# A change to a kernel

A Trainium2 kernel in Tile for eight cores. Each change is traced through the code before it is run; then its result is given, and at the end why.

## The inputs

From the reference program:

~~~python
D_MODEL = 1024
BATCH = 1
SEQ = 256
DEPTH = 2
N_MIXERS = 2
N_META = 16
N_HEADS = 16
QK_NOPE_DIM = 64
QK_ROPE_DIM = 32
QK_HEAD_DIM = QK_NOPE_DIM + QK_ROPE_DIM
V_HEAD_DIM = 64
Q_LORA_RANK = 384
KV_LORA_RANK = 256
ROPE_THETA = 10000.0
Q_BLOCK = 128
POOL_WINDOWS = (2, 4, 8, 16)
N_POOL_GROUPS = len(POOL_WINDOWS)
POOL_GROUP_DIM = D_MODEL // N_POOL_GROUPS
D_FF = 2816
CONV_WIDTH = 3
NORM_EPS = 1e-6
N_MLA_LAYERS = len(range(0, DEPTH, N_MIXERS))
N_POOL_LAYERS = DEPTH - N_MLA_LAYERS
DEPTH_2 = 1
GLA_HEADS = 4
GLA_DK = 64
GLA_DV = 128
GLA_QK_DIM = GLA_HEADS * GLA_DK
GLA_V_DIM = GLA_HEADS * GLA_DV
GATE_RANK = 16
GATE_NORMALIZER = 16.0
CHUNK = 64
CONV_DIM = 512
IN_SPLITS = (GLA_QK_DIM, GLA_QK_DIM, GLA_V_DIM, GLA_V_DIM, GATE_RANK, CONV_DIM, CONV_DIM, CONV_DIM)
IN_DIM = sum(IN_SPLITS)
MIX_DIM = GLA_V_DIM + CONV_DIM
FFN_HIDDEN = int(math.ceil(8 * D_MODEL / 3 / 256) * 256)
PLE_DIM = 256
_drawn_inputs = setup_float32
def setup_float32(seed=0):
    out = dict(first_inputs(seed))
    for name, value in second_inputs(seed + 1).items():
        if name != "x":
            out[name + "_2"] = value
    return out
def setup_float32(seed=0):
    import zlib
    import numpy as np
    out = dict(_drawn_inputs(seed))
    spreads = {}
    factors = {'ffn_conv_b': 4.541, 'b_gate_2': 7.221, 'gn_g_2': 7.096, 'ln2_g_2': 3.187, 'ln3_g_2': 8.0}
    for name, (base, spread) in spreads.items():
        noise = np.random.default_rng([zlib.crc32(name.encode()), seed]).standard_normal(out[name].shape)
        drawn = base * np.exp(spread * noise) if base else spread * noise
        out[name] = __import__('jax').numpy.asarray(drawn.astype(out[name].dtype))
    for name, factor in factors.items():
        out[name] = (out[name] * factor).astype(out[name].dtype)
    return out
def setup_inputs():
    return {k: jnp.asarray(v).astype(jnp.bfloat16) for k, v in setup_float32(0).items()}
~~~

## The kernel

This version passes the check below. Parts that the changes do not touch are left out, as marked.

~~~python
import math
import contextlib
import numpy as np
import ml_dtypes
from concourse import mybir
import concourse.bass as bass
AF = mybir.ActivationFunctionType
OP = mybir.AluOpType
AX = mybir.AxisListType
BF = mybir.dt.bfloat16
F32 = mybir.dt.float32
STAGE = ''
EPS = 1e-6
GROUPS = [list(range(8))]
ALL = ("core_a", "core_b", "hbm")
def input_shard_spec():
    return {
        "mla_w_uq": (None, None, ALL),
        "mla_w_ukv": (None, None, ALL),
        "ffn_w_down": (None, ALL, None),
        "w_down_2": (None, ALL, None),
        "p_2": (None, None, ALL, None),
    }
def _consts():
    eye = np.eye(128, dtype=np.float32)
    q = np.arange(128)
    mask = np.where(q[:, None] >= q[None, :], 0.0, -1e30).astype(np.float32)
    qsum = (q[:, None] % 32 == q[None, :] % 32).astype(np.float32)
# ... lines 29 to 34 stand in the diff
    inv = 1.0 / (np.float32(10000.0) ** (np.arange(0, 32, 2, dtype=np.float32) / np.float32(32)))
    ang = np.arange(272, dtype=np.float32)[:, None] * inv[None, :]
    c, s = np.cos(ang).T, np.sin(ang).T
# ... lines 38 to 59 stand in the diff
def kernel(tc, ins, outs):
    with contextlib.ExitStack() as es:
        es.enter_context(tc.manual_schedule(engines={
            mybir.EngineType.PE, mybir.EngineType.Pool, mybir.EngineType.DVE, mybir.EngineType.Activation}))
        try:
            _body(tc, ins, outs, es)
        except Done:
            pass
def _body(tc, ins, outs, es):
    nc = tc.nc
    V, A, G, PE, SP = nc.vector, nc.scalar, nc.gpsimd, nc.tensor, nc.sync
    out = outs[0]
    sb = es.enter_context(tc.sbuf_pool(name="sb", bufs=1))
    ps = es.enter_context(tc.psum_pool(name="ps", bufs=1))
    def T(shape, dt, name, bufs=None, tag=None):
        kw = {}
        if bufs:
            kw["bufs"] = bufs
        if tag:
            kw["tag"] = tag
        return sb.tile(shape, dt, name=name, **kw)
    def acc(name, shape=(128, 512), dt=F32):
        return ps.tile(list(shape), dt, name=name, tag="acc", bufs=7)
    sm = acc
    warm_ps = ps.tile([128, 256], F32, name="warm_ps", tag="warm", bufs=1)
    warm_sb = T([128, 256], BF, "warm_sb")
    V.memset(warm_sb[:], 0.0)
    def warm(n, after=None):
        for _ in range(n):
            i = PE.matmul(warm_ps[:, :], warm_sb[:, 0:128], warm_sb[:], start=True, stop=True)
            if after is not None:
                tc.add_manual_dep(i.ins, after.ins.name,
                                  mybir.DependencyInfo(mybir.DependencyClass.NoSync, mybir.DependencyReason.DATA),
                                  reason="warm")
# ... lines 94 to 103 left out
        SP.dma_start(out=out[0, 0:p, 0:min(n, 1024)], in_=t[:, 0:min(n, 1024)])
        if n > 1024:
            SP.dma_start(out=out[0, 128:128 + p, 0:n - 1024], in_=t[:, 1024:n])
        raise Done()
    def mm(o, l, r, start=True, stop=True):
        return PE.matmul(o, l, r, start=start, stop=stop)
    def bkt(ap, n):
        return ap.unsqueeze(2).to_broadcast([ap.shape[0], ap.shape[1], n])
    def btok(ap, k):
        return ap.unsqueeze(1).to_broadcast([ap.shape[0], k, ap.shape[1]])
    cb_np, tab_np, cf_np, pc_np = _consts()
    cb_d = nc.inline_tensor(cb_np, name="cb_d")
    tab_d = nc.inline_tensor(tab_np, name="tab_d")
    cf_d = nc.inline_tensor(cf_np, name="cf_d")
    pc_d = nc.inline_tensor(pc_np, name="pc_d")
    kp_ = "l (k p) -> (l k) p"
    ones = T([128, 128], BF, "ones")
# ... lines 121 to 144 stand in the diff
    G.dma_start(out=gm[3:5], in_=ins["mla_kv_norm"].rearrange(kp_, p=128))
    ga = T([128, 128], BF, "ga")
    gc_ = T([128, 128], BF, "gc_")
    V.memset(ga[:], 0.0)
# ... lines 149 to 156 stand in the diff
    SP.dma_start(out=ukv[:], in_=ins["mla_w_ukv"][0].rearrange("(k p) c -> p k c", p=128))
# ... lines 158 to 175 stand in the diff
        h64 = (pid_s // 2) * 64
        par64 = (pid_s % 2) * 64
        SP.dma_start(out=gc_[64:72], in_=ins["pool_scale"].rearrange(kp_, p=128))
        SP.dma_start(out=gc_[72:80], in_=ins["ln1_g_2"].rearrange(kp_, p=128))
        SP.dma_start(out=gc_[80:88], in_=ins["ln2_g_2"].rearrange(kp_, p=128))
        SP.dma_start(out=gc_[88:96], in_=ins["ln3_g_2"].rearrange(kp_, p=128))
        SP.dma_start(out=gc_[101:104, 64:128], in_=ins["conv_w_2"][0, :, bass.ds(pid_s * 64, 64)])
        SP.dma_start(out=gc_[104:105, 0:64], in_=ins["b_gate_2"][:, bass.ds(h64, 64)])
        SP.dma_start(out=gc_[104:105, 64:128], in_=ins["b_gate_2"][:, bass.ds(h64, 64)])
        SP.dma_start(out=gc_[105:106, 0:64], in_=ins["gn_g_2"][:, bass.ds(par64, 64)])
    def load_up(src, name):
        t = T([128, 8, 704], BF, name, tag="wu", bufs=2)
        d = []
        for h in range(2):
            d.append(SP.dma_start(out=t[:, :, 352 * h:352 * h + 352],
                                  in_=src[:, bass.ds(pid * 352 + 2816 * h, 352)].rearrange("(k p) c -> p k c", p=128)))
        return t, d
    def load_down(src, name):
        t = T([128, 3, 1024], BF, name, tag="wdn", bufs=2)
        d = [SP.dma_start(out=t[:, 0:2], in_=src[0:256].rearrange("(k p) c -> p k c", p=128)),
             SP.dma_start(out=t[0:96, 2], in_=src[256:352])]
# ... lines 197 to 213 stand in the diff
    qsum, sgn = cft[:, 0:128], cft[:, 128:129]
    late4 = []
    late5 = []
    wi = T([128, 8, 640], BF, "wi")
    V.memset(wi[:, :, 272:320], 0.0)
    def wcol(dst, off, n):
        late2.append(SP.dma_start(out=wi[:, :, dst:dst + n],
                                  in_=ins["w_in_2"][0][:, off if isinstance(off, slice) else bass.ds(off, n)].rearrange("(k p) c -> p k c", p=128)))
    wcol(0, h64, 64)
    wcol(64, h64 + 256, 64)
    wcol(128, pid * 64 + 1024, 64)
    wcol(192, pid * 64 + 2064, 64)
    wcol(256, slice(1536, 1552), 16)
    wcol(320, pid * 64 + 1552, 64)
# ... lines 228 to 231 left out
    for j in range(2):
        late2.append(SP.dma_start(out=wgu[:, 64 * j:64 * j + 64], in_=ins["w_gate_up_2"][0, :, bass.ds(h64, 64)]))
    wout = T([128, 8, 1024], BF, "wout", tag="wo", bufs=1)
    late3.append(SP.dma_start(out=wout[0:64], in_=ins["w_out_2"][0, 0:512].rearrange("(k p) c -> p k c", p=64)))
    late3.append(SP.dma_start(out=wout[64:128], in_=ins["w_out_2"][0, 512:1024].rearrange("(k p) c -> p k c", p=64)))
    wu[2], d = load_up(ins["w_gate_upffn_2"][0], "wu2")
    late4 += d
    wdn[2], d = load_down(ins["w_down_2"][0], "wdn2")
    late4 += d
    wpg = T([128, 8, 1024], BF, "wpg", tag="wdg", bufs=1)
    late5.append(SP.dma_start(out=wpg[:], in_=ins["w_ple_gate_2"][0].rearrange("(k p) c -> p k c", p=128)))
    wpp = T([128, 2, 1024], BF, "wpp")
    late3.append(SP.dma_start(out=wpp[:], in_=ins["w_ple_proj_2"][0].rearrange("(k p) c -> p k c", p=128)))
    pt = T([32, 256], BF, "pt")
    late3.append(SP.dma_start(out=pt[:], in_=ins["p_2"][0, 0]))
    lnf = T([128, 256], BF, "lnf")
    for q in range(4):
        late3.append(SP.dma_start(out=lnf[32 * q:32 * q + 32],
                                  in_=ins["lnf_g_2"][256 * q:256 * q + 256].unsqueeze(0).partition_broadcast(32)))
    epst = T([128, 1], F32, "epst")
    V.memset(epst[:], EPS)
    gbt = T([128, 3, 16], F32, "gbt")
    V.memset(gbt[:], 0.0)
    warm(14)
    gnm = T([128, 16], F32, "gnm")
    g_mixpre = [gnm[:, 0:8], gnm[:, 8:16]]
    def rstd_from(ss, n, width, name, parts=128, out=None, sub=None):
        l = T([parts, width], F32, name + "_l", tag="rs_l", bufs=2)
        A.activation(l[:], ss, AF.Ln, scale=1.0 / n, bias=epst[0:parts])
        if out is not None:
            A.activation(out, l[:] if sub is None else l[:, sub], AF.Exp, scale=-0.5)
            return out
# ... lines 264 to 286 stand in the diff
    V.memset(osend[:, 0, 0:1], 0.0)
# ... lines 288 to 406 stand in the diff
    rsum = T([128, 6], F32, "rsum")
    pts = T([128, 2, 656], BF, "pts", tag="usb", bufs=1)
    sA = acc("sA", (128, 2, 160))
    sB = []
    for h in range(2):
        b = acc(f"sB{h}", (128, 272))
        mm(b[:, 0:256], qsb[:, h, 144:272], ksb[:, h, 16:272], True, False)
        mm(b[:, 128:256], ident, maskn, False, True)
        mm(b[:, 256:272], qsb[:, h, 144:272], ksb[:, h, 0:16])
        sB.append(b)
        mm(sA[:, h, 0:128], qsb[:, h, 16:144], ksb[:, h, 16:144], True, False)
        mm(sA[:, h, 0:128], ident, maskn, False, True)
        mm(sA[:, h, 128:144], qsb[:, h, 16:144], ksb[:, h, 0:16])
        mm(sA[:, h, 144:160], qsb[:, h, 0:128], ksb[:, h, 0:16], True, False)
        mm(sA[:, h, 144:160], ident, maskn[:, 0:16], False, True)
    def mx(c, src):
        V.tensor_reduce(nm[:, c:c + 1], src, axis=AX.X, op=OP.max, negate=True)
    def ex(c, dst, src):
        A.activation(dst, src, AF.Exp, bias=nm[:, c:c + 1], accum_out=rsum[:, c:c + 1])
# ... lines 426 to 432 stand in the diff
        mx(4 + h, sA[:, h, 144:160])
# ... lines 434 to 445 stand in the diff
        norm(2 + h, pB[:, h, 0:272])
        norm(h, pA[:, h, 0:144])
        norm(4 + h, pM[:, h, 0:16])
        t = acc(f"ptp{h}", (128, 656), BF)
        pt_.append(t)
        PE.transpose(t[:, 128:256], pB[:, h, 0:128], ident)
        PE.transpose(t[:, 256:384], pB[:, h, 128:256], ident)
        PE.transpose(t[:, 528:656], pB[:, h, 256:384], ident)
        PE.transpose(t[:, 0:128], pA[:, h, 0:128], ident)
        PE.transpose(t[:, 384:512], pM[:, h], ident)
        PE.transpose(t[:, 400:528], pA[:, h, 128:256], ident)
    op_ = [acc(f"op{h}", (128, 272)) for h in range(2)]
    for h in range(2):
        V.tensor_copy(pts[:, h, 0:384], pt_[h][:, 0:384])
        A.copy(pts[:, h, 384:656], pt_[h][:, 384:656])
        po = op_[h][64 * h:64 * h + 64]
        mm(po[:, :], vsb[:, 2, h], pts[:, h, 384:656], True, False)
        mm(po[:, 16:272], vsb[:, 0, h], pts[:, h, 0:256], False, False)
        mm(po[:, 144:272], vsb[:, 1, h], pts[:, h, 256:384], False, True)
    def windows(dst0, dst, src, eng):
        (eng.copy if eng is A else eng.tensor_copy)(dst0, src[:, 0:48])
        base = src[:, 31:80]
        win = bass.AP(base.tensor, base.offset, [list(base.ap[0]), [32, 7], [1, 49]])
        (eng.copy if eng is A else eng.tensor_copy)(dst, win)
    def a2a(dst, src, stream):
        with tc.collective(replica_groups=GROUPS, shared_outs=[dst[:]], sems=1, stream=stream) as cc:
            (recv,) = cc.sems
            inc = cc.remote_dma_broadcast_einops(dst[:], src[:], remote_sem=recv, rearrange="R p S f -> S p R f")
            cc.wait_inc(recv, inc, acquire=[dst[:]])
            return cc
    def ag(dst, src, stream):
        with tc.collective(replica_groups=GROUPS, shared_outs=[dst[:]], sems=1, stream=stream) as cc:
            (recv,) = cc.sems
# ... lines 479 to 497 stand in the diff
    gn = T([128, 128], F32, "gn")
    gp = sm("gp", (128, 128), BF)
    PE.transpose(gp[:, :], ga[:, :], ident)
    V.tensor_copy(gn[:], gp[:])
    g_mixpost = [gn[:, 16:24], gn[:, 24:32]]
    g_ffnpre = [gn[:, 32:40], gn[:, 40:48]]
    g_ffnpost = [gn[:, 48:56], gn[:, 56:64]]
    gg1 = T([128, 8], F32, "gg1")
    V.tensor_tensor(gg1[:], g_mixpost[0], g_ffnpre[0], op=OP.mult)
    w34p, w34, w34a = (bass.ds(p * 2 + 1, 34) for p in (pid_p, pid_v, pid_a))
    xg = T([128, 8, 34], F32, "xg")
    G.tensor_tensor(xg[:], xw[:, :, w34p], bkt(g_ffnpre[0], 34), op=OP.mult)
    FT = ((0, 128), (128, 128), (256, 96))
    for i, (c0, n) in enumerate(FT):
        gp2 = sm(f"gp2{i}", (128, 16), BF)
        PE.transpose(gp2[0:n, :], gb[:, c0:c0 + n], ident[0:16, 0:16])
# ... lines 514 to 516 left out
    dgl = [None, None]
    def build_dg(l):
        dg = dgl[l] = T([128, 2, 3, 3, 128], BF, f"dg{l}", tag="dg", bufs=1)
        for hf in range(2):
            for i, (c0, n) in enumerate(FT):
                for j in range(3):
                    c = l * 6 + j * 2 + hf
                    if l == 0 and j == 2:
                        A.activation(dg[0:n, hf, i, j, 0:n], ident[0:n, 0:n], AF.Copy, scale=gbt[0:n, i, c:c + 1])
                    else:
                        V.tensor_scalar(dg[0:n, hf, i, j, 0:n], ident[0:n, 0:n], gbt[0:n, i, c:c + 1], None, op0=OP.mult)
    build_dg(0)
    warm(16)
    mo = [acc(f"mo{h}", (128, 4, 49)) for h in range(2)]
# ... lines 531 to 536 stand in the diff
        sq = T([128, 8, n], BF, name + "sq", tag="pn_sq", bufs=2)
        ss = sm(name + "ss", (128, n))
        for h in range(2):
            A.activation(sq[:, 4 * h:4 * h + 4], y[h][:, :, :] if isinstance(y, list) else y[:, 4 * h:4 * h + 4], AF.Square)
        for k in range(8):
            mm(ss[:, :], ones[:] if gss is None else gss[:, k], sq[:, k], k == 0, k == 7)
        if col:
            cs = sm(name + "cs", (128, 1))
            for k in range(8):
                mm(cs[0:n, :], sq[:, k], ones[:, 0:1], k == 0, k == 7)
            V.tensor_copy(s11[:], cs[0:n, :])
        return ss
    s11 = T([49, 1], F32, "s11")
    def scaled(y, n, g, name):
        yg = T([128, 8, n], F32, name, tag="pn_yg", bufs=3)
        if isinstance(y, list):
            for h in range(2):
                V.tensor_tensor(yg[:, 4 * h:4 * h + 4], y[h], bkt(g[:, 4 * h:4 * h + 4], n), op=OP.mult)
        else:
            V.tensor_tensor(yg[:], y, bkt(g, n), op=OP.mult)
        return yg
    def mul_add(yg, r, base, out):
        V.tensor_tensor(yg[:], yg[:], btok(r, 8), op=OP.mult)
        V.tensor_tensor(out, yg[:], base, op=OP.add)
# ... lines 561 to 564 left out
    def ag2(hall, hs, hs_fn, rall, rs_fn):
        flat = "p r k t -> p r (k t)"
        with tc.collective(replica_groups=GROUPS, shared_outs=[hall[0][:], hall[1][:], rall[:]], sems=3, stream="s") as cc:
            inc = []
            for h in range(2):
                hs_fn(h)
                inc.append(cc.remote_dma_broadcast_einops(
                    hall[h][:].rearrange(flat), hs[:, 4 * h:4 * h + 4].rearrange("p k t -> p (k t)"),
                    remote_sem=cc.sems[h], repeat="R p f -> S p R f"))
            row = rs_fn()
            inc.append(cc.remote_dma_broadcast_einops(rall[:], row[:], remote_sem=cc.sems[2], repeat="R p f -> S p R f"))
            for i, t in enumerate((hall[0], hall[1], rall)):
                cc.wait_inc(cc.sems[i], inc[i], acquire=[t[:]])
    def mul_add_half(yg, r, base, out):
        def fn(h):
            ks = [slice(0, 4), slice(4, 8)]
            if h == 0:
                for k in ks:
                    V.tensor_tensor(yg[:, k], yg[:, k], btok(r, 4), op=OP.mult)
            V.tensor_tensor(out[:, ks[h]], yg[:, ks[h]], base[:, ks[h]], op=OP.add)
# ... lines 585 to 588 left out
    r = rstd_from(ss[:, :], 1024, 49, "b1")
    hs1 = T([128, 8, 34], BF, "hs1")
    h1 = T([128, 8, 49], F32, "h1")
    warm(24)
    def rs1():
        mul_add(y1, r[:], xw[:], h1[:])
        ss = square_sum(h1[:], 49, "c1", None, True)
        warm(3)
        row = T([128, 34], F32, "row1")
        rstd_from(ss[:, :], 1024, 49, "c1", out=row[:], sub=w34a)
# ... lines 599 to 603 left out
    h1b = T([128, 8, 49], BF, "h1b", tag="qsb", bufs=1)
    G.tensor_copy(h1b[:], h1[:])
    gn2 = T([128, 128], F32, "gn2")
    gp = sm("gpc", (128, 128), BF)
    PE.transpose(gp[:, :], gc_[:, :], ident)
# ... lines 609 to 619 left out
    for k in range(8):
        G.tensor_scalar(gss[:, k], ones[:], sc2[:, k:k + 1], None, op0=OP.mult)
    def silu_parts(x, n, w, name, bias=None):
        e = T([128, w], F32, name + "e", tag="si_e", bufs=2)
        if bias is None:
            A.activation(e[0:n], x, AF.Exp, scale=-1.0)
        else:
            A.activation(e[0:n], x, AF.Exp, scale=-1.0, bias=bias)
        l = T([128, w], F32, name + "l", tag="si_l", bufs=2)
        A.activation(l[0:n], e[0:n], AF.Ln, bias=1.0)
        s = T([128, w], F32, name + "s", tag="si_s", bufs=3)
        A.activation(s[0:n], l[0:n], AF.Exp, scale=-1.0)
# ... lines 632 to 634 left out
    def conv_ffn(hall, rall, l, slots, send, recv, gate, behind):
        w, wd = wu[l], wdn[l]
# ... lines 637 to 645 left out
        def up(i, hf, ks=range(8)):
            c0, n = FT[i]
            if (i, hf) not in us:
                us[i, hf] = acc(f"u{l}{i}{hf}", (128, 272))
            u = us[i, hf]
            for k in ks:
                t, kk = kt_(hall, k)
                ii = mm(u[0:n, :], w[:, k, 352 * hf + c0:352 * hf + c0 + n], t[:, :, kk, :], k == 0, k == 7)
# ... lines 654 to 659 left out
        def conv(i, hf):
            c0, n = FT[i]
            u = usb[0:n, hf, i]
            cs[i, hf] = c = acc(f"c{l}{i}{hf}", (128, nout))
# ... lines 664 to 671 left out
        def gate_(i):
            n = FT[i][1]
            sl[i] = T([128, nout], BF, f"sl{l}{i}", tag="si_o", bufs=3)
            V.scalar_tensor_tensor(sl[i][0:n], cs[i, 0][0:n, :], gbt[0:n, i, 12 + 2 * l:13 + 2 * l], sg[i][0:n],
                                   op0=OP.add, op1=OP.mult)
        def val(i):
            n = FT[i][1]
            V.scalar_tensor_tensor(act[0:n, i, o1:o1 + nout], cs[i, 1][0:n, :], gbt[0:n, i, 13 + 2 * l:14 + 2 * l], sl[i][0:n],
                                   op0=OP.add, op1=OP.mult)
        for ks in (range(4), range(4, 8)):
            up(0, 0, ks)
            up(1, 0, ks)
# ... lines 684 to 707 left out
    def down(act, l, nout, send, recv, slots, middle=None, behind=None, before=None):
        w = wdn[l]
        ds_ = {}
        flat = "p r k t -> p r (k t)"
        def part(f, i):
            c0, n = FT[i]
            if i == 0:
                ds_[f] = acc(f"d{l}{f}", (128, nout))
            mm(ds_[f][:, :], w[0:n, i, 128 * f:128 * f + 128], act[0:n, i, 0:nout], i == 0, i == 2)
            if i == 2:
# ... lines 718 to 720 left out
                if slots:
                    (A.copy if eng is A else V.tensor_copy)(t[:, :, ff, :], d[:, :].rearrange("p (r t) -> p r t", r=8))
                else:
                    b0 = d[:, 0:273]
                    win = bass.AP(b0.tensor, b0.offset, [list(b0.ap[0]), [32, 8], [1, 49]])
                    (A.copy if eng is A else V.tensor_copy)(t[:, :, ff, :], win)
        with tc.collective(replica_groups=GROUPS, shared_outs=[recv[0][:], recv[1][:]], sems=2, stream="s") as cc:
            def bc(h):
                return cc.remote_dma_broadcast_einops(recv[h][:].rearrange(flat), send[h][:].rearrange(flat),
                                                      remote_sem=cc.sems[h], rearrange="R p S f -> S p R f")
# ... lines 731 to 742 left out
            inc = [bc(0)]
# ... lines 744 to 746 left out
            inc.append(bc(1))
            if behind:
                behind()
            for h in range(2):
                cc.wait_inc(cc.sems[h], inc[h], acquire=[recv[h][:]])
    def rs_sum(recv, n, name, gate=None):
        f = [acc(f"{name}{h}", (128, 4, n)) for h in range(2)]
        for h in range(2):
            for r in range(8):
                i = mm(f[h][:, :, :], ident, recv[h][:, r], r == 0, r == 7)
# ... lines 757 to 761 left out
    z1 = T([49, 1024], BF, "z1", tag="tr_sq", bufs=1)
    def mixer(x, ks, zp):
        for g in ks:
            for k in range(2):
                mm(zp[0:49, 256 * (g % 2):256 * (g % 2) + 256], x[:, 2 * g + k], wg[:, g, k], k == 0, k == 1)
    def behind1():
        wgv = wg[:].rearrange("p g k c -> p (g k) c")
        for k in range(8):
            if k % 2:
                A.activation(wgv[:, k], wgv[:, k], AF.Copy, scale=g_mixpre[1][:, k:k + 1])
            else:
                V.tensor_scalar(wgv[:, k], wgv[:, k], g_mixpre[1][:, k:k + 1], None, op0=OP.mult)
        warm(8)
        for h in range(2):
            zp = acc(f"zp1{h}", (128, 512))
# ... lines 777 to 779 left out
            else:
                A.copy(z1[:, 0:512], zp[0:49, :])
        warm(4)
    conv_ffn(hall, rall, 0, False, fsend, frecv, lambda i: gate_loads(late, i), behind1)
    f1 = rs_sum(frecv, 49, "f1", lambda i: gate_loads(late2, i))
# ... lines 785 to 787 left out
    pq = T([128, 2, 8, 49], BF, "pq", tag="cn", bufs=1)
    yg = T([128, 8, 49], F32, "y1b", tag="pn_yg", bufs=3)
    for h in range(2):
        A.activation(sqf[:, H[h]], f1[h][:, :, :], AF.Square)
        V.tensor_tensor(yb[:, H[h]], f1[h][:, :, :], bkt(g_ffnpost[0][:, H[h]], 49), op=OP.mult)
        V.tensor_tensor(pq[:, 0, H[h]], yb[:, H[h]], h1b[:, H[h]], op=OP.mult)
        V.tensor_tensor(pq[:, 1, H[h]], yb[:, H[h]], yb[:, H[h]], op=OP.mult)
    for h in range(2):
        V.tensor_tensor(yg[:, H[h]], f1[h][:, :, :], bkt(g_ffnpost[0][:, H[h]], 49), op=OP.mult)
    z2 = T([49, 1024], BF, "z2", tag="usb", bufs=1)
    zp2 = [acc(f"zp2{h}", (128, 512)) for h in range(2)]
    mixer(yb, (0, 1), zp2[0])
    cc3 = sm("cc3", (128, 3))
    for k in range(8):
        mm(cc3[0:49, 0:1], sqf[:, k], ones[:, 0:1], k == 0, k == 7)
    ssr = sm("ssr", (128, 49))
    for k in range(8):
        mm(ssr[:, :], ones[:], sqf[:, k], k == 0, k == 7)
    rc = rstd_from(cc3[0:49, 0:1], 1024, 1, "rc", parts=49)
    rrow = rstd_from(ssr[:, :], 1024, 49, "b2")
    h2 = T([128, 8, 49], F32, "h2", tag="h2", bufs=1)
    G.tensor_tensor(yg[:], yg[:], btok(rrow[:], 8), op=OP.mult)
    G.tensor_tensor(h2[:], yg[:], h1[:], op=OP.add)
    mixer(yb, (2, 3), zp2[1])
    for j in range(2):
        for k in range(8):
            mm(cc3[0:49, 1 + j:2 + j], pq[:, j, k], ones[:, 0:1], k == 0, k == 7)
    ee_ = T([49, 2], F32, "ee_")
    V.tensor_scalar(ee_[:, 0:1], cc3[0:49, 2:3], rc[:], None, op0=OP.mult)
    V.scalar_tensor_tensor(ee_[:, 0:1], cc3[0:49, 1:2], 2.0, ee_[:, 0:1], op0=OP.mult, op1=OP.add)
    V.scalar_tensor_tensor(ee_[:, 0:1], ee_[:, 0:1], rc[:], s11[:], op0=OP.mult, op1=OP.add)
    q_ = rstd_from(ee_[:, 0:1], 1024, 1, "prs", parts=49)
    V.tensor_copy(z2[:, 0:512], zp2[0][0:49, :])
    A.copy(z2[:, 512:1024], zp2[1][0:49, :])
    pm2 = T([49, 2, 4, 34], BF, "pm2")
    V.tensor_scalar(pm2[:, 0], pmat[0:49], q_[:], None, op0=OP.mult)
    V.tensor_scalar(pm2[:, 1], pmat[0:49], q_[:], rc[:], op0=OP.mult, op1=OP.mult)
    dump('h2', h2[:], 392)
    warm(6)
    yp = acc("yp", (128, 8, 34))
# ... lines 828 to 831 left out
    G.tensor_tensor(hg2[:], h2[:, :, 15:49], bkt(g_ffnpre[1], 34), op=OP.mult)
    ss = square_sum(yp[:, :, :], 34, "b3", gss)
    warm(26)
    y2 = scaled(yp[:, :, :], 34, gg2[:], "y2b")
    y1 = scaled(yp[:, :, :], 34, gpp[:], "y1c")
    r = rstd_from(ss[:, :], 1024, 34, "b3")
    hs2 = T([128, 8, 34], BF, "hs2")
    h3 = T([128, 8, 34], F32, "h3")
    def rs2():
        mul_add(y1, r[:], h2[:, :, 15:49], h3[:])
        ss = square_sum(h3[:], 34, "c2")
        warm(4)
        row = T([128, 34], F32, "row2")
        rstd_from(ss[:, :], 1024, 34, "c2", out=row[:])
# ... lines 846 to 883 left out
    def proj(name, c0, p=None, ks=range(8)):
        if p is None:
            p = acc(name, (128, 256))
        for k in ks:
            t, kk = kt_(hall3, k)
            i_ = mm(p[:, :], wi[:, k, c0:c0 + 128], t[:, :, kk, :], k == 0, k == 7)
        return p, i_
    pe_, _ = proj("pe", 256, None, range(4))
    pa, _ = proj("pa", 0, None, range(4))
    _, i_ = proj("pe", 256, pe_, range(4, 8))
# ... lines 894 to 901 left out
    pc, _ = proj("pc", 128)
    pv, _ = proj("pv", 384)
    pd, _ = proj("pd", 448)
# ... lines 905 to 913 left out
    bc = T([128, 256], F32, "bc", tag="f32s", bufs=12)
# ... lines 915 to 1009 left out
    def up3(i, hf, ks=range(8)):
        c0, n = FT[i]
# ... lines 1012 to 1031 left out
        for ks in (range(4), range(4, 8)):
# ... lines 1033 to 1118 left out
    with tc.collective(replica_groups=GROUPS, shared_outs=[oall[q] for q in qs], sems=4, stream="s") as cc:
        incs = []
        for h in range(4):
            incs.append(cc.remote_dma_broadcast_einops(oall[qs[h]], oq[qs[h]], remote_sem=cc.sems[h], repeat="R p f -> S p R f"))
        for h in range(4):
            cc.wait_inc(cc.sems[h], incs[h], acquire=[oall[qs[h]]])
# ... lines 1125 to 1127 left out
~~~

## The check

Each version is built for the chip and then run in the instruction-level simulator with its race detector on. The run must end, and the outputs must be finite and agree with the reference within bounds. A version can fail by a data race, a semaphore race, a deadlock, NaN or inf, wrong values, a read of memory that it has not written, or a refusal by the build. The simulator fills memory that was never written with NaN and refuses most reads of bytes that still belong to an earlier tile. Tile gives a tile its slot at its first write; tiles of one tag take their slots in the order in which the code first writes them, while other ready work may be reordered; a deadlock over slots is found when the kernel is built.

## Change 1, to the kernel above

~~~diff
--- before.py
+++ after.py
@@ -29,6 +29,7 @@
     m64 = (q[:, None] <= q[None, :]).astype(np.float32)
     kd = qsum.copy()
     kd[0:64] = 0.0
+    kd[:, 0:64] = 0.0
     cb = np.concatenate([eye, mask, kd, m64, np.ones((128, 128), np.float32), m64], axis=1).astype(ml_dtypes.bfloat16)
     sgn = np.where(q < 64, 1.0 / 16, -1.0 / 16).astype(np.float32)[:, None]
     tab = np.ones((128, 272), np.float32)
@@ -38,22 +39,24 @@
     tab[64:80], tab[80:96] = c, c
     tab[96:112], tab[112:128] = -s, s
     cf = np.concatenate([qsum, sgn], axis=1).astype(np.float32)
-    sel = np.zeros((8, 128, 3, 49), np.float32)
+    sel = np.zeros((8, 128, 49), np.float32)
     pm = np.zeros((8, 128, 4, 34), np.float32)
     for r in range(8):
         for j in range(49):
             t = 32 * r - 1 + j
-            if t >= 16:
-                sel[r, (t - 16) % 128, (t - 16) // 128, j] = 1.0
+            if t >= 32 * r + 16:
+                sel[r, t - 32 * r, j] = 1.0
+            elif t >= 16:
+                sel[r, 48 + t - 16 - 32 * (r - 1), j] = 1.0
             elif t >= 0:
-                sel[r, t, 2, j] = 1.0
+                sel[r, t, j] = 1.0
         for g, w in enumerate((2, 4, 8, 16)):
             for j in range(34):
                 t = 32 * r + 14 + j
                 for u in range(max(0, t - w + 1), t + 1):
                     pm[r, u - 32 * r + 1, g, j] = 1.0 / min(t + 1, w)
                 pm[r, j + 15, g, j] -= 1.0
-    pc = np.concatenate([sel.reshape(8, 128, 147), pm.reshape(8, 128, 136)], axis=2).astype(ml_dtypes.bfloat16)
+    pc = np.concatenate([sel, pm.reshape(8, 128, 136)], axis=2).astype(ml_dtypes.bfloat16)
     return cb, tab.astype(np.float32), cf, pc
 class Done(Exception):
     pass
@@ -121,24 +124,25 @@
     V.memset(ones[:], 1.0)
     gm = T([128, 128], BF, "gm")
     V.memset(gm[:], 0.0)
-    xt = T([128, 3, 1024], BF, "xt")
-    for p0 in (32, 64, 96):
-        V.memset(xt[p0:p0 + 32, 2], 0.0)
+    xl = T([128, 1024], BF, "xl")
+    V.memset(xl[64:128], 0.0)
     gm0 = T([16, 128], BF, "gm0")
     idt = T([128, 128], BF, "idt")
     G.affine_select(idt[:], ones[:], pattern=[[-1, 128]], compare_op=OP.is_equal, fill=0.0, base=0, channel_multiplier=1)
     ident = idt[:]
-    xv = ins["x"][0].rearrange("(i p) c -> p i c", p=128)
     cbt = T([128, 640], BF, "cbt")
     wdg = T([128, 8, 704], BF, "wdg", tag="wdg", bufs=1)
     wdv = ins["mla_w_dqkv"][0].rearrange("(k p) c -> p k c", p=128)
-    A.dma_start(out=gm0[:], in_=ins["norm_mix_pre"].rearrange(kp_, p=128))
-    SP.dma_start(out=xt[:, 0:2, 0:512], in_=xv[:, :, 0:512])
-    A.dma_start(out=xt[0:32, 2], in_=ins["meta_tokens"][:, :].unsqueeze(0).to_broadcast([2, 16, 1024]))
-    SP.dma_start(out=xt[:, 0:2, 512:1024], in_=xv[:, :, 512:1024])
+    SP.dma_start(out=xl[0:16], in_=ins["meta_tokens"][:, :])
+    SP.dma_start(out=gm0[:], in_=ins["norm_mix_pre"].rearrange(kp_, p=128))
+    pid_a = A.partition_id()
+    A.dma_start(out=xl[16:48], in_=ins["x"][0, bass.ds(pid_a * 32, 32)])
+    tabl = T([128, 48], F32, "tabl")
     SP.dma_start(out=wdg[:, 0:2, 0:672], in_=wdv[:, 0:2])
+    A.dma_start(out=tabl[:, 16:48], in_=tab_d[:, bass.ds(pid_a * 32 + 16, 32)])
+    SP.dma_start(out=wdg[:, 2:4, 0:672], in_=wdv[:, 2:4])
     A.preload_act_table_set("natural_log_exp_and_others")
-    SP.dma_start(out=wdg[:, 2:4, 0:672], in_=wdv[:, 2:4])
+    SP.dma_start(out=tabl[:, 0:16], in_=tab_d[:, 0:16])
     maskn, kdup, mext = cbt[:, 0:128], cbt[:, 128:256], cbt[:, 256:640]
     pid_p = G.partition_id()
     G.dma_start(out=gm[0:3], in_=ins["mla_q_norm"].rearrange(kp_, p=128))
@@ -149,8 +153,6 @@
     V.memset(gc_[:], 0.0)
     SP.dma_start(out=wdg[:, 4:6, 0:672], in_=wdv[:, 4:6])
     SP.dma_start(out=wdg[:, 6:8, 0:672], in_=wdv[:, 6:8])
-    tab = T([128, 272], F32, "tab")
-    SP.dma_start(out=tab[:], in_=tab_d[:, :])
     uq_r = T([128, 3, 192], BF, "uq_r")
     SP.dma_start(out=uq_r[:], in_=ins["mla_w_uq"][0].rearrange("(k p) c -> p k c", p=128))
     ukv = T([128, 2, 256], BF, "ukv")
@@ -158,18 +160,21 @@
     SP.dma_start(out=cbt[:], in_=cb_d[:, 128:768])
     pid_s = SP.partition_id()
     pid_v = V.partition_id()
-    pid_a = A.partition_id()
-    pct = T([128, 283], BF, "pct")
+    early = []
+    SP.dma_start(out=xl[48:80], in_=ins["x"][0, bass.ds(((pid_s + 7) % 8) * 32, 32)])
+    pct = T([128, 185], BF, "pct")
     SP.dma_start(out=pct[:], in_=pc_d[bass.ds(pid_s, 1)].rearrange("o p c -> p (o c)"))
-    sel = pct[:, 0:147].rearrange("p (i j) -> p i j", i=3)
-    pmat = pct[:, 147:283].rearrange("p (g j) -> p g j", g=4)
+    sel = pct[:, 0:49]
+    pmat = pct[:, 49:185].rearrange("p (g j) -> p g j", g=4)
+    wo = T([128, 8, 1024], BF, "wo", tag="wo", bufs=1)
+    for k in range(0, 8, 2):
+        early.append(SP.dma_start(out=wo[:, k:k + 2],
+                                  in_=ins["mla_w_o"][0].rearrange("(k p) c -> p k c", p=128)[:, k:k + 2]))
     gb = T([16, 352], BF, "gb")
     for d0, nm_, n in ((16, "norm_mix_post", 16), (32, "norm_ffn_pre", 16), (48, "norm_ffn_post", 16)):
         SP.dma_start(out=ga[d0:d0 + n, :], in_=ins[nm_].rearrange(kp_, p=128))
     SP.dma_start(out=gb[0:12], in_=ins["ffn_conv_w"].rearrange("l j (h c) -> (l j h) c", h=2)[:, bass.ds(pid_s * 352, 352)])
     SP.dma_start(out=gb[12:16], in_=ins["ffn_conv_b"].rearrange("l (h c) -> (l h) c", h=2)[:, bass.ds(pid_s * 352, 352)])
-    wo = T([128, 8, 1024], BF, "wo", tag="wo", bufs=1)
-    SP.dma_start(out=wo[:], in_=ins["mla_w_o"][0].rearrange("(k p) c -> p k c", p=128))
     h64 = (pid_s // 2) * 64
     pid = pid_s
     def load_gains():
@@ -197,17 +202,20 @@
         return t, d
     wu = [None, None, None]
     wdn = [None, None, None]
-    wu[0], _ = load_up(ins["ffn_w_up"][0], "wu0")
-    wdn[0], _ = load_down(ins["ffn_w_down"][0], "wdn0")
+    wu[0], d = load_up(ins["ffn_w_up"][0], "wu0")
+    early.append(d[0])
+    late0 = [d[1]]
     load_gains()
     late = []
+    late2 = []
+    wdn[0], d = load_down(ins["ffn_w_down"][0], "wdn0")
+    late += d
     wg = T([128, 4, 2, 256], BF, "wg")
     late.append(SP.dma_start(out=wg[:], in_=ins["pool_w_group"][0].rearrange("g (k p) c -> p g k c", p=128)))
     wu[1], d = load_up(ins["ffn_w_up"][1], "wu1")
     late += d
     wdn[1], d = load_down(ins["ffn_w_down"][1], "wdn1")
-    late += d
-    late2 = []
+    late2 += d
     late3 = []
     cft = T([128, 129], F32, "cft")
     late3.append(SP.dma_start(out=cft[:], in_=cf_d[:, :]))
@@ -264,23 +272,26 @@
         r = T([parts, width], F32, name + "_r", tag="rs_r", bufs=3)
         A.activation(r[:], l[:], AF.Exp, scale=-0.5)
         return r
-    XT = ((0, 128, 16), (1, 128, 144), (2, 16, 0))
-    ssx = T([128, 3], F32, "ssx")
-    V.memset(ssx[:], 0.0)
-    lnsc = T([128, 1], F32, "lnsc")
-    V.memset(lnsc[:], math.log(96 ** -0.5))
-    kr = T([128, 272], BF, "kr")
-    V.memset(kr[0:64], 0.0)
+    ssx = T([48, 1], F32, "ssx")
+    c75 = T([128, 128], BF, "c75")
+    V.memset(c75[:], 0.75)
+    c128 = T([128, 128], BF, "c128")
+    V.memset(c128[:], 1.0 / 128)
+    cmk = T([128, 3, 128], BF, "cmk")
+    V.memset(cmk[:], 0.0)
+    uk = T([128, 2, 2, 128], BF, "uk")
+    V.memset(uk[:], 0.0)
+    rkm = T([128, 128], F32, "rkm")
+    V.memset(rkm[:], 0.0)
+    V.memset(rkm[64:128, 0:16], 1.0)
+    rowsend = T([128, 2, 32], F32, "rowsend")
+    V.memset(rowsend[64:128, 1], 1.0)
     vsb = T([128, 3, 2, 64], BF, "vsb")
     V.memset(vsb[:, 2], 0.0)
     pA = T([128, 2, 256], BF, "pA", tag="pA", bufs=1)
     V.memset(pA[:, :, 144:256], 0.0)
     pB = T([128, 2, 384], BF, "pB", tag="gss", bufs=1)
     V.memset(pB[:, :, 272:384], 0.0)
-    three = T([128, 128], BF, "three")
-    V.memset(three[:], 3.0)
-    two = T([128, 128], BF, "two")
-    V.memset(two[:], 2.0)
     pM = T([128, 2, 128], BF, "pM", tag="mix", bufs=1)
     V.memset(pM[:, :, 16:128], 0.0)
     osend = T([128, 8, 49], BF, "osend")
@@ -288,119 +299,136 @@
     identf = T([128, 128], F32, "identf")
     G.tensor_copy(identf[:], ident)
     junk = T([128, 1024], BF, "junk", tag="fsend0", bufs=1)
-    for i, p, c in XT:
-        A.activation(junk[0:p], xt[0:p, i], AF.Square, accum_out=ssx[0:p, i:i + 1])
-    xT = T([128, 8, 272], BF, "xT", tag="dg", bufs=1)
-    cp = {}
+    A.activation(junk[0:48], xl[0:48], AF.Square, accum_out=ssx[:])
+    xT = T([128, 8, 48], BF, "xT")
     gp = sm("gpm", (128, 16), BF)
     PE.transpose(gp[:, :], gm0[:], ident[0:16, 0:16])
     V.tensor_copy(gnm[:], gp[:, :])
-    def xtr(k):
-        tp = sm(f"xtp{k}", (128, 272), BF)
-        PE.transpose(tp[:, 0:128], xt[:, 2, 128 * k:128 * k + 128], ident)
-        PE.transpose(tp[:, 16:144], xt[:, 0, 128 * k:128 * k + 128], ident)
-        PE.transpose(tp[:, 144:272], xt[:, 1, 128 * k:128 * k + 128], ident)
-        V.tensor_scalar(xT[:, k], tp[:, :], g_mixpre[0][:, k:k + 1], None, op0=OP.mult)
-    def dq(j, ks):
-        if j not in cp:
-            cp[j] = acc(f"cp{j}", (128, 272))
-        c0 = 128 * j if j < 5 else 576
-        for k in ks:
-            mm(cp[j][:, :], wdg[:, k, c0:c0 + 128], xT[:, k], k == 0, k == 7)
+    tpx = sm("tpx", (128, 8, 48), BF)
+    for k in range(8):
+        PE.transpose(tpx[:, k], xl[0:48, 128 * k:128 * k + 128], ident[0:48, 0:48])
+    V.tensor_tensor(xT[:], tpx[:, :, :], bkt(g_mixpre[0], 48), op=OP.mult)
     for i in range(4):
         G.tensor_copy(wdg[:, 2 * i:2 * i + 2, 672:688], wdg[:, 2 * i:2 * i + 2, 656:672])
         G.tensor_copy(wdg[:, 2 * i:2 * i + 2, 688:704], wdg[:, 2 * i:2 * i + 2, 640:656])
     uq = T([128, 3, 2, 128], BF, "uq")
     uqv = uq_r[:].rearrange("p k (h c) -> p k h c", h=2)
-    tabs = T([128, 272], F32, "tabs", tag="f32s", bufs=12)
-    epx = T([128, 272], BF, "epx", tag="h2", bufs=1)
-    epc = T([128, 3], F32, "epc")
+    epx = T([128, 48], BF, "epx")
     gqk = T([128, 5], F32, "gqk")
-    csq = T([128, 5, 272], BF, "csq", tag="tr_sq", bufs=1)
-    cn = T([128, 5, 272], BF, "cn", tag="cn", bufs=1)
+    csq = T([128, 5, 48], BF, "csq")
     ksb = T([128, 2, 272], BF, "ksb")
     qsb = T([128, 2, 272], BF, "qsb", tag="qsb", bufs=1)
-    for k in range(8):
-        xtr(k)
-    for k in range(0, 4, 2):
-        for j in range(6):
-            dq(j, (k, k + 1))
-    for j in range(6):
-        dq(j, (4, 5))
+    ssb = sm("ssb", (128, 48))
+    mm(ssb[:, :], ssx[:].to_broadcast([48, 128]), identf[0:48, 0:48])
+    V.tensor_scalar(epx[:], ssb[:], EPS / 1024, EPS * EPS, op0=OP.mult, op1=OP.add)
+    s_x = rstd_from(ssb[:], 1024, 48, "sx")
     gq = sm("gq", (128, 128), BF)
     PE.transpose(gq[:, :], gm[:, :], ident)
     V.tensor_copy(gqk[:], gq[:, 0:5])
+    gk = T([128, 3, 48], F32, "gk")
+    V.tensor_copy(gk[:, 0:2], bkt(gqk[:, 3:5], 48))
+    V.tensor_tensor(gk[:, 2], tabl[:], s_x[:], op=OP.mult)
+    cpq = acc("cpq", (128, 3, 48))
+    cpk = acc("cpk", (128, 3, 48))
+    first = set()
+    for k0 in range(0, 8, 2):
+        for j in (3, 4, 0, 1, 2, 5):
+            c = cpq if j < 3 else cpk
+            c0 = 128 * j if j < 5 else 576
+            for k in (k0, k0 + 1):
+                mm(c[:, j % 3], wdg[:, k, c0:c0 + 128], xT[:, k], (j < 3) not in first, k == 7 and j in (2, 5))
+                first.add(j < 3)
+        if k0 < 6:
+            warm(4)
+    ss2 = sm("ss2", (128, 2, 48))
+    l2 = T([128, 2, 48], F32, "l2")
+    rq = T([128, 48], F32, "rq")
+    tqm = T([128, 16], F32, "tqm")
+    cmq = T([128, 3, 16], BF, "cmq")
+    latq = T([128, 3, 32], BF, "latq")
+    latk = T([128, 3, 32], BF, "latk")
+    laq = T([128, 8, 3, 32], BF, "laq")
+    lak = T([128, 8, 3, 32], BF, "lak")
+    rowa = T([128, 8, 2, 32], F32, "rowa")
+    flat = "p a t -> p (a t)"
+    flatr = "p r a t -> p r (a t)"
+    with tc.collective(replica_groups=GROUPS, shared_outs=[laq[:], lak[:], rowa[:]], sems=3, stream="s") as cc:
+        incs = []
+        def bc(i, dst, src):
+            incs.append(cc.remote_dma_broadcast_einops(dst[:].rearrange(flatr), src[:].rearrange(flat),
+                                                       remote_sem=cc.sems[i], repeat="R p f -> S p R f"))
+        V.tensor_tensor(latq[:], cpq[:, :, 16:48], bkt(gqk[:, 0:3], 32), op=OP.mult)
+        A.activation(csq[:, 3:5], cpk[:, 0:2], AF.Square, scale=1.0 / 16)
+        bc(0, laq, latq)
+        V.tensor_tensor(latk[:], cpk[:, :, 16:48], gk[:, :, 16:48], op=OP.mult)
+        A.activation(csq[:, 0:3], cpq[:, :, :], AF.Square, scale=0.5)
+        bc(1, lak, latk)
+        mm(ss2[:, 1], c128[:], epx[:], True, False)
+        for j in (3, 4):
+            mm(ss2[:, 1], ones[:], csq[:, j], False, j == 4)
+        mm(ss2[:, 0], c75[:], epx[:], True, False)
+        for j in range(3):
+            mm(ss2[:, 0], ones[:], csq[:, j], False, j == 2)
+        A.activation(l2[:], ss2[:, :, :], AF.Ln)
+        A.activation(rq[:], l2[:, 0], AF.Exp, scale=-0.5)
+        A.activation(rowsend[0:64, 1], l2[0:64, 1, 16:48], AF.Exp, scale=-0.5)
+        V.tensor_tensor(rowsend[:, 0], rq[:, 16:48], tabl[:, 16:48], op=OP.mult)
+        bc(2, rowa, rowsend)
+        V.tensor_copy(uq[:, :, :, 0:96], uqv)
+        V.tensor_copy(uq[:, :, :, 96:112], uqv[:, :, :, 80:96])
+        V.tensor_copy(uq[:, :, :, 112:128], uqv[:, :, :, 64:80])
+        V.tensor_copy(uk[:, :, :, 0:64], ukv[:].rearrange("p k (h c) -> p k h c", h=2)[:, :, :, 0:64])
+        V.tensor_tensor(cmq[:], cpq[:, :, 0:16], bkt(gqk[:, 0:3], 16), op=OP.mult)
+        V.tensor_tensor(cmk[:, :, 0:16], cpk[:, :, 0:16], gk[:, :, 0:16], op=OP.mult)
+        A.activation(rkm[0:64, 0:16], l2[0:64, 1, 0:16], AF.Exp, scale=-0.5)
+        V.tensor_tensor(tqm[:], rq[:, 0:16], tabl[:, 0:16], op=OP.mult)
+        qkm = sm("qkm", (128, 2, 2, 16))
+        warm(4)
+        for h in range(2):
+            for k in range(3):
+                mm(qkm[:, 0, h], uq[:, k, h], cmq[:, k], k == 0, k == 2)
+            for k in range(2):
+                mm(qkm[:, 1, h], uk[:, k, h], cmk[:, k, 0:16], k == 0, False)
+            mm(qkm[:, 1, h], kdup, cmk[:, 2, 0:16], False, True)
+        V.tensor_tensor(qsb[:, :, 0:16], qkm[:, 0], btok(tqm[:], 2), op=OP.mult)
+        V.tensor_tensor(ksb[:, :, 0:16], qkm[:, 1], btok(rkm[:, 0:16], 2), op=OP.mult)
+        warm(12)
+        for i, t in enumerate((laq, lak, rowa)):
+            cc.wait_inc(cc.sems[i], incs[i], acquire=[t[:]])
+    def gate_loads(lst, inst):
+        for d in lst:
+            tc.add_manual_dep(d.ins, inst.ins.name,
+                              mybir.DependencyInfo(mybir.DependencyClass.Sync, mybir.DependencyReason.DATA),
+                              reason="late load")
+    qp = [acc(f"qp{h}", (128, 256)) for h in range(2)]
+    kp = [acc(f"kp{h}", (128, 256)) for h in range(2)]
     for h in range(2):
-        G.tensor_copy(uq[:, :, h, 0:96], uqv[:, :, h])
-        G.tensor_copy(uq[:, :, h, 96:112], uqv[:, :, h, 80:96])
-        G.tensor_copy(uq[:, :, h, 112:128], uqv[:, :, h, 64:80])
-    def sqc(j):
-        A.activation(csq[:, j], cp[j][:, :], AF.Square)
-    def cne(j):
-        V.tensor_scalar(cn[:, j], cp[j][:, :], gqk[:, j:j + 1], None, op0=OP.mult)
-    ssb = sm("ssb", (128, 272))
-    for i, p, c in XT:
-        mm(ssb[:, c:c + p], ssx[:, i:i + 1].to_broadcast([128, 128]), identf[:, 0:p])
-    V.tensor_scalar(epx[:], ssb[:], EPS / 1024, EPS * EPS, op0=OP.mult, op1=OP.add)
-    s_x = rstd_from(ssb[:], 1024, 272, "sx")
-    V.tensor_scalar(epc[:], ssx[:], EPS / 1024, EPS * EPS, op0=OP.mult, op1=OP.add)
-    V.tensor_tensor(tabs[64:128], tab[64:128], s_x[64:128], op=OP.mult)
-    for j in range(3):
-        dq(j, (6, 7))
-        sqc(j)
-        cne(j)
-    dq(3, (6, 7))
-    sqc(3)
-    cne(3)
-    ssq_ = sm("sscq", (128, 272))
-    for j in range(3):
-        mm(ssq_[:, :], ones[:], csq[:, j], j == 0, False)
-    mm(ssq_[:, :], three[:], epx[:], False, True)
-    lq = T([128, 272], F32, "lq", tag="f32s", bufs=12)
-    A.activation(lq[:], ssq_[:, :], AF.Ln, scale=1.0 / 384)
-    dq(4, (6, 7))
-    sqc(4)
-    rq = T([128, 272], F32, "rq", tag="f32s", bufs=12)
-    A.activation(rq[:], lq[:], AF.Exp, scale=-0.5, bias=lnsc[:])
-    A.activation(cn[:, 4], cp[4][:, :], AF.Copy, scale=gqk[:, 4:5])
-    dq(5, (6, 7))
-    tabq = T([128, 272], F32, "tabq", tag="f32s", bufs=12)
-    V.tensor_tensor(tabq[:], tab[:], rq[:], op=OP.mult)
-    V.tensor_tensor(kr[64:128], cp[5][64:128, :], tabs[64:128], op=OP.mult)
-    qp = []
+        for k in range(3):
+            i_ = mm(qp[h][:, :], uq[:, k, h], laq[:, :, k], k == 0, k == 2)
+            if h == 0 and k == 0:
+                gate_loads(early, i_)
     for h in range(2):
-        qp.append(acc(f"qp{h}", (128, 272)))
-        for k in range(3):
-            mm(qp[h][:, :], uq[:, k, h], cn[:, k], k == 0, k == 2)
-    ssk_ = sm("ssck", (128, 272))
-    for j in range(3, 5):
-        mm(ssk_[:, :], ones[:], csq[:, j], j == 3, False)
-    mm(ssk_[:, :], two[:], epx[:], False, True)
-    krp = acc("krp", (128, 272))
-    mm(krp[:, :], kdup, kr[:])
-    lk = T([128, 272], F32, "lk", tag="f32s", bufs=12)
-    A.activation(lk[:], ssk_[:, :], AF.Ln, scale=1.0 / 256)
-    rk = T([128, 272], F32, "rk", tag="f32s", bufs=12)
-    A.activation(rk[:], lk[:], AF.Exp, scale=-0.5)
-    kp = []
-    for h in range(2):
-        kp.append(acc(f"kp{h}", (128, 272)))
         for k in range(2):
-            mm(kp[h][:, :], ukv[:, k, 128 * h:128 * h + 128], cn[:, 3 + k], k == 0, k == 1)
-    for h in range(2):
-        A.copy(ksb[64:128, h], krp[64:128, :])
-        V.tensor_tensor(qsb[:, h], qp[h][:, :], tabq[:], op=OP.mult)
-    for h in range(2):
-        V.tensor_tensor(ksb[0:64, h], kp[h][0:64, :], rk[0:64], op=OP.mult)
+            mm(kp[h][:, :], uk[:, k, h], lak[:, :, k], k == 0, False)
+        mm(kp[h][:, :], kdup, lak[:, :, 2], False, True)
+    TT = ((0, 128), (1, 128), (2, 16))
     vp = acc("vp", (128, 3, 2, 64))
     vs = sm("vs", (128, 3))
-    for i, p, c in XT:
+    for i, p in TT:
         for k in range(2):
             rhs = ukv[:, k].rearrange("p (h c) -> p h c", h=2)[:, :, 64:128]
-            mm(vp[:, i], cn[:, 3 + k, c:c + 128], rhs, k == 0, k == 1)
-    for i, p, c in XT:
-        for k in range(2):
-            mm(vs[:, i:i + 1], csq[:, 3 + k, c:c + 128], ones[:, 0:1], k == 0, k == 1)
+            mm(vp[:, i], lak[:, 4 * i:4 * i + 4, k] if i < 2 else cmk[:, k], rhs, k == 0, k == 1)
+    for i, p in TT:
+        mm(vs[:, i:i + 1], rowa[:, 4 * i:4 * i + 4, 1] if i < 2 else rkm[:], identf[:, 0:1])
+    vc = T([128, 3], F32, "vc")
+    for h in range(2):
+        V.tensor_tensor(qsb[:, h, 16:272].rearrange("p (r t) -> p r t", r=8),
+                        qp[h][:, :].rearrange("p (r t) -> p r t", r=8), rowa[:, :, 0], op=OP.mult)
+        V.tensor_tensor(ksb[:, h, 16:272].rearrange("p (r t) -> p r t", r=8),
+                        kp[h][:, :].rearrange("p (r t) -> p r t", r=8), rowa[:, :, 1], op=OP.mult)
+    A.copy(vc[:], vs[:, :])
+    for i, p in TT:
+        A.activation(vsb[0:p, i], vp[0:p, i], AF.Copy, scale=vc[0:p, i:i + 1])
     dump('k', ksb[:], 544)
     dump('q', qsb[:], 544)
     nm = T([128, 6], F32, "nm")
@@ -426,7 +454,6 @@
     def norm(c, p):
         V.reciprocal(rsum[:, c:c + 1], rsum[:, c:c + 1])
         V.tensor_scalar(p, p, rsum[:, c:c + 1], None, op0=OP.mult)
-    vc = T([128, 3], F32, "vc")
     for h in range(2):
         mx(2 + h, sB[h][:, :])
         mx(h, sA[:, h, 0:144])
@@ -434,12 +461,6 @@
         ex(2 + h, pB[:, h, 0:272], sB[h][:, :])
         ex(h, pA[:, h, 0:144], sA[:, h, 0:144])
         ex(4 + h, pM[:, h, 0:16], sA[:, h, 144:160])
-        if h == 0:
-            V.scalar_tensor_tensor(vc[:], vs[:, :], 1.0 / 256, epc[:], op0=OP.mult, op1=OP.add)
-    A.activation(vc[:], vc[:], AF.Ln)
-    A.activation(vc[:], vc[:], AF.Exp, scale=-0.5)
-    for i, p, c in XT:
-        A.activation(vsb[0:p, i], vp[0:p, i], AF.Copy, scale=vc[0:p, i:i + 1])
     pt_ = []
     warm(10)
     for h in range(2):
@@ -479,19 +500,13 @@
             inc = cc.remote_dma_broadcast_einops(dst[:], src[:], remote_sem=recv, repeat="R p f -> S p R f")
             cc.wait_inc(recv, inc, acquire=[dst[:]])
             return cc
-    def gate_loads(lst, inst):
-        for d in lst:
-            tc.add_manual_dep(d.ins, inst.ins.name,
-                              mybir.DependencyInfo(mybir.DependencyClass.Sync, mybir.DependencyReason.DATA),
-                              reason="late load")
     orecv = T([128, 8, 49], BF, "orecv")
     for h, e in ((0, V), (1, A)):
         w = slice(64 * h, 64 * h + 64)
         windows(osend[w, 0, 1:49], osend[w, 1:8], op_[h][w, 0:272], e)
     xwp = acc("xwp", (128, 8, 49))
     for k in range(8):
-        for i in range(3):
-            mm(xwp[:, k], xt[:, i, 128 * k:128 * k + 128], sel[:, i], i == 0, i == 2)
+        mm(xwp[:, k], xl[:, 128 * k:128 * k + 128], sel)
     a2a(orecv, osend, "s")
     xw = T([128, 8, 49], F32, "xw")
     V.tensor_copy(xw[:], xwp[:, :, :])
@@ -531,6 +546,8 @@
     for f in range(8):
         for r in range(8):
             i_ = mm(mo[f // 4][:, f % 4], wo[:, r, 128 * f:128 * f + 128], orecv[:, r], r == 0, r == 7)
+            if f == 0 and r == 0:
+                gate_loads(late0, i_)
             if f == 7 and r == 7:
                 gate_loads(late, i_)
     def square_sum(y, n, name, gss=None, col=False):
~~~

### Trace

1. The diff, in order.
 - `_consts`: `kd[:, 0:64] = 0`; `sel` becomes [8,128,49] with new row numbers; `pc` is 185 columns wide.
 - Loads: `xt` is replaced by `xl` [128,1024] (16 meta rows, 32 own rows, 32 rows of the previous core); `tab` by `tabl` [128,48]; `pid_a` moves up.
 - SP queue: `wo` is cut in four and put in `early`; `wu0` is split between `early` and `late0`; `wdn0` goes to `late`, `wdn1` to `late2`.
 - Constants: `ssx` [48,1], `c75`, `c128`, `cmk`, `uk`, `rkm`, `rowsend`.
 - Compute: latents for 48 tokens in `cpq`/`cpk`; a three-semaphore collective into `laq`, `lak`, `rowa`; then q, k, v from the gathered data. `vc` moves and the `epc` path goes. Tags `dg`, `cn`, `tr_sq`, `h2` and `f32s` lose early users.
 - `gate_loads` moves up; `xwp` uses one matmul per k; `late0` is gated in `mo`.

2. `sel`. Core r needs t = 32r-1 to 32r+47. At r=3, j=0, t=95 is below 112, so the row is 48+95-16-64 = 63. That holds `x` row 64+15 = 79 = 95-16, as required. j=16 gives t=111, row 79; j=17 gives t=112, row 16, own row 0; j=48 gives row 47. At r=0, t=0..15 picks meta rows 0..15, and t=-1 stays zero. Core 0 loads core 7's rows in 48:80, finite and unselected. `pct[:, 0:49]` and `pct[:, 49:185]` add to 185.

3. Are all 128 rows of `xl` written before `xwp`? DMAs fill 0:16, 16:48 and 48:80; `V.memset(xl[64:128], 0.0)` fills the rest. The overlap 64:80 is memset then DMA in code order, which Tile orders. Before that, the transposes and `junk` read only 0:48. Closed.

4. `ssx` has lost its memset. `accum_out=ssx[:]` covers all 48 rows, and the `rsum` columns are produced by the same kind of output without a shown memset. Its broadcast matmul has K=48 against `identf[0:48, 0:48]`, giving `ssb[m, n] = ssx[n]`, both operands F32.

5. `tpx` is 8*48*2 = 768 bytes, inside a bank. Each transpose starts at 96k bytes, with an even run of 48. The Trainium skill's PSUM page says that 2-byte transposes write aligned word pairs, and these satisfy that. The V multiply has one PSUM input.

6. `cpq`, `cpk` written bits. Each is 576 bytes in its own bank. For `cpk`, j=3,k=0 has start true; j=3,k=1 accumulates; j=4,k=0 has start false. Does that add stale data? By the PSUM page, the `first_mm` cleared the entire bank over all quadrants written (M=128), so j=4 and j=5 overwrite first and then add. `cpq` begins at j=0 likewise. The last trips k=7 stop on j=5 and j=2, each last in its bank. Closed.

7. Normalisation. For q, (0.5c)^2 summed is 96·mean(c²), and 128·0.75·epx is 96·epx, so the old 96^-0.5 is folded in. For k, (c/16)^2 sums to the mean, and 128/128·epx adds epx. `ss2[:, 1]` completes before the start on `ss2[:, 0]` clears bits; data survives. Closed.

8. Rope through `kdup`. `cpk[:, 2]` comes from wdg columns 576:704; rows 0:64 are ordinary latent columns, finite, and meet zero rows of `kd`. Output columns 0:64 are now zero too, so adding it into `kp` leaves the nope rows alone, while `uk[..., 64:128]` is zero for the rope rows. `gk[:, 2] = tabl*s_x` carries the scale, and `rowsend[64:128, 1]` is 1.0. The change to `kd` is required and consistent.

9. Who writes the gathered bytes? `latq` and `latk` are written whole before `bc(0)` and `bc(1)`. `rowsend[:, 0]` is written by V; plane 1 by the memset and by A on rows 0:64, before `bc(2)`. The flattened patterns "p (a t)" to "p r (a t)" mirror `ag2`. Three increments meet three separate semaphores, each waited with `acquire=[t[:]]` before the `qp` matmuls. No two sends share a semaphore.

10. Meta. `cmk[:, :, 0:16]` is written over zeros; `rkm[0:64, 0:16]` by A, `[64:128, 0:16]` by memset. `qkm` groups are finished one by one, so a later start harms none. `qsb`/`ksb` columns 0:16 come from here and 16:272 from the gather: whole width covered.

11. v. For i=0, `lak[:, 0:4, k]` is four blocks of 32 tokens, 128 columns; i=1 uses cores 4..7; i=2 uses `cmk`. `vs` extracts row 0 of `rowa`/`rkm`, which is rk. Is a stationary operand of shape [128,4,32] legal? The skill's SBUF page describes operands as start plus step/count pairs with partitions from dim 0; this has dim 0 on partitions. No printed line shows a refusal, though a builder check cannot be seen.

12. PSUM slots, tag `acc`, 7. First writes: `gpm`, `tpx`, `ssb`, `gq`, `cpk`, `cpq`, `ss2`, then `qkm`, `qp0`, `qp1`, `kp0`, `kp1`, `vp` and `vs` take the seven slots that these free. The readers of each predecessor precede on their engines: `cmq` and `cmk` read cp before the `qkm` matmuls need them. The three score tiles then take slots that such readers free, as the `qsb`/`ksb` multiplies do for `qkm` and `qp0`, and these need nothing later. No cycle.

13. `early` gating. `wo` and half of `wu0` wait for the first `qp` matmul. Does anything before that need a load behind them? `uq_r`, `ukv`, `cbt`, `pct` and `xl` are issued earlier; `ga`, `gb` and gains are used after attention. `late0` waits for mo f=0,r=0, which needs `wo` and `orecv` only, and `up` comes after it.

14. `wdn0` now sits in `late`, which is gated at mo's end and again through `lambda i: gate_loads(late, i)` inside `conv_ffn(... 0 ...)`. If that gate hangs on an instruction after `down`, it is a cycle. The call itself is left out; `up` keeps `ii = mm(...)`, a matmul that does not read `wdn0`, so no cycle shows in the printed lines. `wdn1` in `late2` waits for `f1`, after layer 0's `down` and before layer 1's. `late2` is created before that append and its later reset is removed.

15. Space. Removed tiles (`xt`, `tab`, `three`, `two`, `kr`, larger `cn`/`tr_sq` slots) nearly offset the roughly 13 KiB added; the total cannot be formed. Names: the later `bc = T(...)` rebinds only after the sends; `flat` is local in `ag2` and `down`. No printed line still reads `tab`, `XT` or `epc`.

16. Weighing. Arithmetic, coverage, slots and semaphores close. The riskiest new access is the read of `laq`/`lak`/`rowa`, closed by `cc.wait_inc(cc.sems[i], incs[i], acquire=[t[:]])`. What remains is a possible cycle at the unseen `late` gate, then a builder refusal of the 3-D stationary operand. The forecast is a pass.

Verdict before the run: it passes the check (chance of passing: 76 in 100).

### Result

The version was refused by the build.

~~~text
AssertionError: matmul: the stationary operand (lhsT) lowers to [[768, 128], [96, 4], [1, 32]], which must be a [K, M] pattern with exactly one free dimension (got 3 dims including the partition dim); slice or rearrange lhsT so its free dims merge (the compiler back end: "RHS AP can only have one free dimension")
~~~

## Trying a fix

Step 11 asked about this operand and let it pass. In `lak` [128, 8, 3, 32] a partition row has 8*3*32 = 768 elements and a core's block 3*32 = 96, so `lak[:, 4 * i:4 * i + 4, k]` lowers to [768, 128], [96, 4], [1, 32]. The step of 96 is not 32, so the two free dimensions cannot merge; the added `vp` matmul passes them as the stationary operand, which may have one. The `vs` matmul repeats the slip with `rowa[:, 4 * i:4 * i + 4, 1]`, blocks 2*32 = 64 apart. Both need their 256 gathered tokens contiguous, in core order. Local copies supply that and leave the three sends and the moving operands of `qp` and `kp` as they are.

~~~diff
--- before.py
+++ after.py
@@ -415,10 +415,15 @@
     vp = acc("vp", (128, 3, 2, 64))
     vs = sm("vs", (128, 3))
+    lakv = T([128, 2, 256], BF, "lakv", tag="f32s", bufs=12)
+    rowav = T([128, 256], F32, "rowav", tag="f32s", bufs=12)
+    for k in range(2):
+        V.tensor_copy(lakv[:, k].rearrange("p (r t) -> p r t", r=8), lak[:, :, k])
+    V.tensor_copy(rowav[:].rearrange("p (r t) -> p r t", r=8), rowa[:, :, 1])
     for i, p in TT:
         for k in range(2):
             rhs = ukv[:, k].rearrange("p (h c) -> p h c", h=2)[:, :, 64:128]
-            mm(vp[:, i], lak[:, 4 * i:4 * i + 4, k] if i < 2 else cmk[:, k], rhs, k == 0, k == 1)
+            mm(vp[:, i], lakv[:, k, 128 * i:128 * i + 128] if i < 2 else cmk[:, k], rhs, k == 0, k == 1)
     for i, p in TT:
-        mm(vs[:, i:i + 1], rowa[:, 4 * i:4 * i + 4, 1] if i < 2 else rkm[:], identf[:, 0:1])
+        mm(vs[:, i:i + 1], rowav[:, 128 * i:128 * i + 128] if i < 2 else rkm[:], identf[:, 0:1])
     vc = T([128, 3], F32, "vc")
     for h in range(2):
~~~

Each stationary operand now has one free run of 128, and token 32r+t sits at column 32r+t, as `vp` needs. The copies read after the waits on `lak` and `rowa`. Both tiles take 1024 bytes per partition in the `f32s` slots, which the change freed early, so no space is added. Left-out users of that tag and a second fault behind the refused build, such as total space, remain the risks. A pass is more likely than not. Chance of passing: 77 in 100.

The patched version was refused by the build.

~~~text
ValueError: Not enough space for pool "sb" with 208.40625 kb per partition, max_allocated=0 in MemoryType.SB. There was 207.8740234375 kb per partition left
Pool allocated at kernel.py:75
~~~

### A second try, on top of the first

The first fault is gone; one that it hid now shows. Pool `sb` asks for 208.40625 kb per partition and 207.8740234375 are left: 0.5322265625 kb, 545 bytes, too many. The first try's two tiles share the existing `f32s` slots, so likely did not grow it. The change took `xT` out of tag `dg` and `csq` out of `tr_sq`, giving each its own memory: 8*48*2 = 768 and 5*48*2 = 480 bytes. Meanwhile `dg` still holds 2*3*3*128*2 = 4608 bytes for `build_dg` and `tr_sq` at least 2048 for `z1`. A repair has to free 545 bytes; putting both tiles back under their old tags frees 1248. They are local and last read by the latent and `ss2` matmuls, well before `build_dg(0)` and `z1`. Sharing slots of the gathered tiles would also do, but involves remote writes.

~~~diff
--- before.py
+++ after.py
@@ -301,5 +301,5 @@
     junk = T([128, 1024], BF, "junk", tag="fsend0", bufs=1)
     A.activation(junk[0:48], xl[0:48], AF.Square, accum_out=ssx[:])
-    xT = T([128, 8, 48], BF, "xT")
+    xT = T([128, 8, 48], BF, "xT", tag="dg", bufs=1)
     gp = sm("gpm", (128, 16), BF)
     PE.transpose(gp[:, :], gm0[:], ident[0:16, 0:16])
@@ -316,5 +316,5 @@
     epx = T([128, 48], BF, "epx")
     gqk = T([128, 5], F32, "gqk")
-    csq = T([128, 5, 48], BF, "csq")
+    csq = T([128, 5, 48], BF, "csq", tag="tr_sq", bufs=1)
     ksb = T([128, 2, 272], BF, "ksb")
     qsb = T([128, 2, 272], BF, "qsb", tag="qsb", bufs=1)
~~~

Taking 1248 bytes, 1.21875 kb, off 208.40625 leaves 207.1875 kb, 0.6865 under what is left. Both tags had these tiles as early users in the passing kernel, with the same order of first writes, so no new cycle over slots is expected. What remains is a fault that neither refusal let the check reach: a race in the new gather, the unseen `late` gate, or wrong values. The arithmetic traced so far favours a pass. Chance of passing: 77 in 100.

The patched version passed the check.

The run confirms both repairs: the build accepts the contiguous stationary slices, the pool fits, and outputs and race checks pass; the patched version was not run on a chip. It cures both faults and keeps the sharded latents and the gather. In the `vp` and `vs` matmuls it gives up direct reads from the gathered tiles for three Vector copies, and the separate slots of `xT` and `csq`. The `csq` hunk was not tested alone: 768 bytes from `xT` already exceed 545.

## Why change 1 failed

The deciding rule is the build's own: in a plain matmul lhsT may have one free dimension, and blocks of several contiguous elements, like those here, merge only when their step equals the length of the run inside them. Before the change the printed data slices in the stationary place, such as `cn[:, 3 + k, c:c + 128]`, were single runs.

The second rule is the pool's: the slots of all tags in `sb` have to fit together in one partition. A tile without a tag, if no other tile has its name, gets its own memory for the whole kernel, while one that shares a tag costs nothing when the slot is already as large. The old `xT`, 8*272*2 = 4352 bytes, fitted into the 4608 bytes of `dg` in that way. The old `csq`, 5*272*2 = 2720 bytes, shared `tr_sq` with the 2048 bytes of `z1`; on the printed lines it set the size of that slot, and at 480 bytes the new one fits inside it.

Neither refused version yielded a program, so nothing of them reaches a chip.

The trace in hindsight. Step 11 went wrong. It reached the deciding question, "Is a stationary operand of shape [128,4,32] legal?", and closed it with "No printed line shows a refusal", that is, on the absence of a rule. It also leaned on the SBUF page's account of operand patterns in general, which does not show that lhsT may have two free dims. It computed the steps neither for `lak` nor for `rowa`.

The old code pointed the same way: visible data slices in the stationary place had one free dim, while multi-dim patterns stood as moving operands, as `t[:, :, kk, :]` does in `up`. The rule itself is not printed before the message. Step 16 then ranked this refusal below an unseen gate and forecast a pass.

Step 15 left the space total open, rightly, since lines are left out. Step 16 then named only two remaining risks and dropped space, which was the second fault. The diff showed `xT` and `csq` losing their tags while `dg` and `tr_sq` kept later users. The `dg` slot stayed at 4608 bytes or more and saved nothing; `tr_sq` could shrink from 2720 bytes towards 2048, and by how much rests on left-out lines. Back under their tags the two new tiles need no memory of their own.

Step 12's order of first writes in `acc` holds.

To carry over. When a change moves gathered data into the stationary place of a matmul, compute the lowered [step, count] list of each lhsT slice and check that its free dims merge into one. A slice with such separate blocks can stand as the moving operand, as `lak[:, :, k]` does in the patched version. When a tile loses its tag, count its bytes as new unless the old slot shrinks with it, and carry an open space total into the forecast.
